# A change to a kernel

A Trainium2 kernel in Tile. Each change is traced through the code before it is run; then its result is given, and at the end why.

## The inputs

From the reference program:

~~~python
D_MODEL = 1024
BATCH = 1
SEQ = 512
DEPTH = 2
ATT_HEAD_DIM = 64
ATT_WIDTH = D_MODEL // 2
ATT_HEADS = ATT_WIDTH // ATT_HEAD_DIM
Q_BLOCK = 128
LRU_WIDTH = D_MODEL
LRU_BLOCK_DIM = 64
LRU_BLOCKS = LRU_WIDTH // LRU_BLOCK_DIM
LRU_CONV = 4
LRU_C = 8.0
RWKV_HEAD_DIM = 64
RWKV_WIDTH = D_MODEL // 2
RWKV_HEADS = RWKV_WIDTH // RWKV_HEAD_DIM
DECAY_LORA = 64
AAA_LORA = 64
GATE_LORA = 128
RWKV_GN_EPS = 64e-5
D_FF = ((8 * D_MODEL // 3 + 127) // 128) * 128
N_BRANCH = 3
N_SUB = 3
N_ADA = 3 * N_SUB
LN_EPS = 1e-5
DEEPNORM_ALPHA = (2 * DEPTH) ** 0.25
DEEPNORM_BETA = (8 * DEPTH) ** -0.25
ATT_COLS = 3 * ATT_WIDTH + ATT_HEADS
LRU_COLS = 2 * LRU_WIDTH
RWKV_COLS = 3 * RWKV_WIDTH + DECAY_LORA + AAA_LORA + GATE_LORA
GATE_COLS = N_BRANCH * D_MODEL
D_IN = ATT_COLS + LRU_COLS + RWKV_COLS + GATE_COLS
kernel_name = "hybrid_fox_rglru_rwkv7_macaron_deepnorm"
~~~

The reference program's inputs, by name, type and shape:

~~~text
x: float32 [1, 512, 1024]
c: float32 [1, 1024]
ada_w: float32 [2, 1024, 9216]
ada_b: float32 [2, 9216]
ln_g: float32 [2, 3, 1024]
ln_b: float32 [2, 3, 1024]
ffn_up: float32 [2, 2, 1024, 5632]
ffn_down: float32 [2, 2, 2816, 1024]
w_in: float32 [2, 1024, 8456]
fox_f_bias: float32 [2, 8]
lru_conv_w: float32 [2, 4, 1024]
lru_conv_b: float32 [2, 1024]
lru_ga_w: float32 [2, 16, 64, 64]
lru_ga_b: float32 [2, 1024]
lru_gx_w: float32 [2, 16, 64, 64]
lru_gx_b: float32 [2, 1024]
lru_lambda: float32 [2, 1024]
rwkv_mu: float32 [2, 1792]
rwkv_w0: float32 [2, 512]
rwkv_w2: float32 [2, 64, 512]
rwkv_a0: float32 [2, 512]
rwkv_a2: float32 [2, 64, 512]
rwkv_g2: float32 [2, 128, 512]
rwkv_k_k: float32 [2, 512]
rwkv_k_a: float32 [2, 512]
rwkv_r_k: float32 [2, 8, 64]
rwkv_gn_w: float32 [2, 512]
rwkv_gn_b: float32 [2, 512]
w_proj_a: float32 [2, 512, 1024]
w_proj_b: float32 [2, 1024, 1024]
w_proj_c: float32 [2, 512, 1024]
w_out: float32 [2, 1024, 1024]
~~~

## The kernel

This version passes the check below. Parts that the changes do not touch are left out, as marked.

~~~python
import math
from contextlib import ExitStack
import concourse.bass as bass
import concourse.tile as tile
from concourse import mybir
from concourse._compat import with_exitstack
from concourse.masks import make_identity
F32 = mybir.dt.float32
F32R = mybir.dt.float32r
AF = mybir.ActivationFunctionType
ALU = mybir.AluOpType
PSUM = bass.MemoryType.PSUM
P = 128
S = 512
D = 1024
DFF = 2816
NT = S // P
KB = D // P
ALPHA = 4 ** 0.25
LN_EPS = 1e-5
U8 = mybir.dt.uint8
I32 = mybir.dt.int32
H = 8
DH = 64
NC = S // 64
WBASE = {"raw": 3, "hi": 4}
WEXT = {"raw": 0, "hi": 5}
BANKS = {"g": 2, "s": 3, "r": 2, "c": 1}
WIDE = {"g": "ggrr", "s": "sssc"}
CHUNKS = (4, 4, 4, 5, 5)
EXPC = math.exp(-0.5)
GN_EPS = 64e-5
LRU_C = 8.0
O_ATT, O_LRU, O_RWKV, O_GATE = 0, 1544, 3592, 5384
VECS = [("lru_conv_w", 32), ("lru_conv_b", 8), ("lru_ga_b", 8), ("lru_gx_b", 8), ("lru_lambda", 8),
        ("rwkv_mu", 14), ("rwkv_w0", 4), ("rwkv_a0", 4), ("rwkv_k_k", 4), ("rwkv_k_a", 4), ("rwkv_r_k", 4),
        ("rwkv_gn_w", 4), ("rwkv_gn_b", 4)]
class Trunk:
    def __init__(self, ctx, tc, a, out):
        self.tc, self.nc, self.a, self.out = tc, tc.nc, a, out
        self.bg = []
        self.n = 0
        self.on_pool = False
        self.wmode, self.wcount = "all", {"raw": -1, "hi": -1}
        self.cp = ctx.enter_context(tc.tile_pool(name="const", bufs=1))
        self.wp = ctx.enter_context(tc.tile_pool(name="weights", bufs=1))
        self.sp = ctx.enter_context(tc.tile_pool(name="small", bufs=3))
        self.pp = ctx.enter_context(tc.tile_pool(name="psum", bufs=1, space=PSUM))
        self.wide, self.turn = True, {"g": -1, "s": -1}
        self.dp = ctx.enter_context(tc.tile_pool(name="spill", bufs=1, space=bass.MemoryType.DRAM))
        self.xs = self.dp.tile([S, D], F32, name="xspill")
        nc, cp = self.nc, self.cp
        self.hhi = cp.tile([P, KB, S], F32R, name="hhi")
        self.hlo = cp.tile([P, KB, S], F32R, name="hlo")
        self.ident = cp.tile([P, P], F32, name="ident")
        make_identity(nc, self.ident)
        self.ones = cp.tile([P, P], F32, name="ones")
        nc.vector.memset(self.ones, 1.0)
        self.mhalf = cp.tile([P, 8], F32, name="mhalf")
        nc.vector.memset(self.mhalf, -0.5)
        self.masks()
    def masks(self):
        nc, cp = self.nc, self.cp
        with self.tc.tile_pool(name="mk", bufs=1) as mp:
            s = mp.tile([P, 64], I32, name="mk_s")
            t = mp.tile([P, 64], I32, name="mk_t")
            x = mp.tile([P, 64], I32, name="mk_x")
            e = mp.tile([P, 64], I32, name="mk_e")
            f = mp.tile([P, 64], I32, name="mk_f")
            nc.gpsimd.iota(s, pattern=[[0, 64]], base=0, channel_multiplier=1)
            nc.gpsimd.iota(t, pattern=[[1, 64]], base=0, channel_multiplier=0)
            nc.vector.tensor_scalar(out=s, in0=s, scalar1=63, scalar2=None, op0=ALU.bitwise_and)
            nc.vector.tensor_tensor(out=x, in0=s, in1=t, op=ALU.bitwise_xor)
            self.mq = cp.tile([P, 6, 64], U8, name="mq")
            self.mt = cp.tile([P, 6, 64], U8, name="mt")
            for l in range(6):
                nc.vector.tensor_scalar(out=e, in0=x, scalar1=l, scalar2=None, op0=ALU.arith_shift_right)
                nc.vector.tensor_scalar(out=e, in0=e, scalar1=1, scalar2=None, op0=ALU.is_equal)
                for pos, m in ((t, self.mq), (s, self.mt)):
                    nc.vector.tensor_scalar(out=f, in0=pos, scalar1=l, scalar2=1, op0=ALU.arith_shift_right,
                                            op1=ALU.bitwise_and)
                    nc.vector.tensor_tensor(out=f, in0=f, in1=e, op=ALU.bitwise_and)
                    nc.vector.tensor_copy(m[:, l, :], f)
            nc.vector.tensor_tensor(out=e, in0=t, in1=s, op=ALU.is_gt)
            nc.vector.tensor_tensor(out=f, in0=t, in1=s, op=ALU.is_ge)
            self.amask = cp.tile([P, 2, P], F32, name="amask")
            for par in range(2):
                r0, a0 = (0, 64) if par == 0 else (64, 0)
                nc.vector.tensor_copy(self.amask[:, par, r0 : r0 + 64], f)
                nc.vector.tensor_copy(self.amask[:, par, a0 : a0 + 64], e)
        self.id64 = cp.tile([P, 64], F32, name="id64")
        nc.vector.tensor_copy(self.id64[0:64], self.ident[0:64, 0:64])
        nc.vector.tensor_copy(self.id64[64:P], self.ident[64:P, 64:P])
        self.hones = cp.tile([P, P], F32, name="hones")
        nc.vector.memset(self.hones, 0.0)
        nc.vector.memset(self.hones[0:64, 0:64], 1.0)
        nc.vector.memset(self.hones[64:P, 64:P], 1.0)
        self.causal = cp.tile([P, P], F32, name="causal")
        nc.vector.memset(self.causal, 0.0)
        nc.gpsimd.affine_select(out=self.causal, in_=self.causal, pattern=[[-1, P]], compare_op=ALU.is_ge,
                                fill=-1e30, base=0, channel_multiplier=1)
    def nm(self, s):
        self.n += 1
        return f"{s}_{self.n}"
    def ps(self, tag):
        if self.wide:
            self.turn[tag] = i = (self.turn[tag] + 1) % 4
            tag = WIDE[tag][i]
        return self.pp.tile([P, 512], F32, tag=tag, bufs=BANKS[tag], name=self.nm("p" + tag))
    def open_res(self):
        self.res = ExitStack()
        self.lp = self.res.enter_context(self.tc.tile_pool(name=self.nm("res"), bufs=1, reuse_waits="tile"))
        self.xt = self.lp.tile([P, NT, D], F32, name=self.nm("xt"))
        self.gb = self.lp.tile([P, D], F32, name=self.nm("gb"))
        self.lng = self.lp.tile([P, D], F32, name=self.nm("lng"))
        self.lnb = self.lp.tile([P, D], F32, name=self.nm("lnb"))
    def slot(self, kind):
        nb, ne = WBASE[kind], WEXT[kind]
        if self.wmode == "base" or not ne:
            return self.wp, nb
        if self.wmode == "ext":
            return self.we, ne
        i = self.wcount[kind] = (self.wcount[kind] + 1) % (nb + ne)
        return (self.wp, nb) if i < nb else (self.we, ne)
    def open_we(self):
        self.wes = ExitStack()
        self.we = self.wes.enter_context(self.tc.tile_pool(name=self.nm("we"), bufs=1, reuse_waits="tile"))
    def raw(self, *aps):
        pool, n = self.slot("raw")
        t = pool.tile([P, 2048], F32, tag="raw", bufs=n, name=self.nm("raw"))
        views, o = [], 0
        for ap in aps:
            k, c = ap.shape[1], ap.shape[2]
            v = t[:, o : o + k * c].rearrange("p (k c) -> p k c", k=k)
            self.nc.sync.dma_start(out=v, in_=ap)
            views.append(v)
            o += k * c
        return views
    def split_w(self, v, pool=None, bufs=None):
        k, c = v.shape[1], v.shape[2]
        if pool is None:
            pool, bufs = self.slot("hi")
        hi = pool.tile([P, k, c], F32R, tag="hi", bufs=bufs, name=self.nm("hi"))
        lo = pool.tile([P, k, c], F32R, tag="lo", bufs=bufs, name=self.nm("lo"))
        self.nc.scalar.activation(hi, v, AF.Copy)
        eng = self.nc.gpsimd if self.on_pool else self.nc.vector
        eng.tensor_tensor(out=lo, in0=v, in1=hi.bitcast(F32), op=ALU.subtract)
        return hi, lo
    def mm3(self, ps, lhi, llo, rhi, rlo, start, stop):
        mm = self.nc.tensor.matmul
        mm(out=ps, lhsT=lhi, rhs=rhi, start=start, stop=False)
        mm(out=ps, lhsT=lhi, rhs=rlo, start=False, stop=False)
        mm(out=ps, lhsT=llo, rhs=rhi, start=False, stop=stop)
    def bg_step(self, n=1):
        for _ in range(n):
            while self.bg:
                try:
                    next(self.bg[0])
                    break
                except StopIteration:
                    self.bg.pop(0)
            if not self.bg:
                return
    def bg_drain(self):
        while self.bg:
            self.bg_step()
    def load_c(self):
        nc = self.nc
        c8 = self.lp.tile([P, D], F32, tag="tmp", bufs=1, name="c8")[0:KB, 0:P]
        nc.sync.dma_start(out=c8, in_=self.a["c"].rearrange("o (k p) -> (o k) p", p=P))
        ps = self.ps("s")
        nc.tensor.transpose(ps[:, 0:KB], c8, self.ident[0:KB, 0:KB])
        self.cact = self.cp.tile([P, KB], F32, name="cact")
        nc.scalar.activation(self.cact, ps[:, 0:KB], AF.Silu)
    def ada(self, l, v, dst, const, op):
        nc = self.nc
        w = self.a["ada_w"][l, :, v * D : (v + 1) * D].rearrange("(k p) f -> p k f", p=P)
        acc = self.wp.tile([P, D], F32, tag="acc", bufs=1, name=self.nm("acc"))
        nc.gpsimd.memset(acc, 0.0)
        nc.sync.dma_start(out=acc[0:1, :], in_=self.a["ada_b"][l : l + 1, v * D : (v + 1) * D])
        for kk in range(KB // 2):
            (r,) = self.raw(w[:, 2 * kk : 2 * kk + 2, :])
            for i in range(2):
                k = 2 * kk + i
                nc.vector.scalar_tensor_tensor(out=acc, in0=r[:, i, :], scalar=self.cact[:, k : k + 1], in1=acc,
                                               op0=ALU.mult, op1=ALU.add)
            yield
        ps = self.ps("s")
        for k in range(KB):
            nc.tensor.matmul(out=ps[:, k : k + 1], lhsT=acc[:, k * P : (k + 1) * P],
                             rhs=self.ones[:, 0:1], start=True, stop=True)
        nc.vector.tensor_scalar(out=dst, in0=ps[:, 0:KB], scalar1=const, scalar2=None, op0=op)
        yield
    def spread(self, g):
        for h in range(2):
            ps = self.ps("s")
            for i in range(4):
                k = 4 * h + i
                self.nc.tensor.matmul(out=ps[:, i * P : (i + 1) * P], lhsT=g[:, k : k + 1].to_broadcast([P, P]),
                                      rhs=self.ident, start=True, stop=True)
            self.nc.vector.tensor_copy(self.gb[:, h * 512 : (h + 1) * 512], ps)
    def col(self, name):
        return self.cp.tile([P, KB], F32, tag=name, bufs=2, name=self.nm(name))
    def rstd(self, ssum, n, eps):
        w = ssum.shape[1]
        v = self.sp.tile([P, w], F32, tag=f"var{w}", bufs=3 if w == 1 else 2, name=self.nm("var"))
        self.nc.vector.tensor_scalar(out=v, in0=ssum, scalar1=1.0 / n, scalar2=eps, op0=ALU.mult, op1=ALU.add)
        r = self.sp.tile([P, w], F32, tag=f"rstd{w}", bufs=3 if w == 1 else 2, name=self.nm("rstd"))
        self.nc.gpsimd.tensor_tensor(out=r, in0=v, in1=self.mhalf[:, 0:w], op=ALU.pow)
        return r
    def stats(self, x, s):
        nc = self.nc
        nm = self.sp.tile([P, 1], F32, tag="nm", name=self.nm("nm"))
        nc.vector.tensor_scalar(out=nm, in0=s, scalar1=-1.0 / D, scalar2=None, op0=ALU.mult)
        junk = self.lp.tile([P, D], F32, tag="xn", bufs=2, name=self.nm("junk"))
        ss = self.sp.tile([P, 1], F32, tag="ss", name=self.nm("ss"))
        nc.scalar.activation(junk, x, AF.Square, bias=nm, accum_out=ss)
        return nm, self.rstd(ss, D, LN_EPS)
    def modulate(self, t, s, sub):
        self.affine(t, self.normed(t, s), *self.mods[sub])
    def normed(self, t, s, tag="s"):
        nc = self.nc
        x = self.xt[:, t, :]
        nm, r = self.stats(x, s)
        nr = self.sp.tile([P, 1], F32, tag="nr", name=self.nm("nr"))
        nc.vector.tensor_tensor(out=nr, in0=nm, in1=r, op=ALU.mult)
        xn = self.lp.tile([P, D], F32, tag="xn", bufs=2, name=self.nm("xn"))
        nc.scalar.activation(xn, x, AF.Identity, bias=nr, scale=r)
        pss = [self.ps(tag), self.ps(tag)]
        for k in range(KB):
            nc.tensor.transpose(pss[k // 4][:, k % 4 * P : (k % 4 + 1) * P], xn[:, k * P : (k + 1) * P], self.ident)
        return pss
    def affine(self, t, pss, sc1, sh, g):
        nc = self.nc
        hf = self.lp.tile([P, KB, P], F32, tag="hf", bufs=1, name=self.nm("hf"))
        for k in range(KB):
            src = pss[k // 4][:, k % 4 * P : (k % 4 + 1) * P]
            if k < 4:
                nc.scalar.activation(hf[:, k, :], src, AF.Identity, bias=sh[:, k : k + 1], scale=sc1[:, k : k + 1])
            else:
                nc.vector.tensor_scalar(out=hf[:, k, :], in0=src, scalar1=sc1[:, k : k + 1],
                                        scalar2=sh[:, k : k + 1], op0=ALU.mult, op1=ALU.add)
        hi = self.hhi[:, :, t * P : (t + 1) * P]
        nc.scalar.activation(hi, hf, AF.Copy)
        nc.vector.tensor_tensor(out=self.hlo[:, :, t * P : (t + 1) * P], in0=hf, in1=hi.bitcast(F32),
                                op=ALU.subtract)
    def load_ln(self, l, s):
        nc = self.nc
        nc.sync.dma_start(out=self.lng, in_=self.a["ln_g"][l, s : s + 1, :].broadcast_to([P, D]))
        nc.sync.dma_start(out=self.lnb, in_=self.a["ln_b"][l, s : s + 1, :].broadcast_to([P, D]))
    def finish(self, t, pss, nxt, add_alpha):
        nc = self.nc
        x = self.xt[:, t, :]
        tmp = self.lp.tile([P, D], F32, tag="tmp", bufs=1, name=self.nm("tmp"))
        s2 = self.sp.tile([P, 2], F32, tag="s2", name=self.nm("s2"))
        for h in range(2):
            c = slice(h * 512, (h + 1) * 512)
            nc.vector.tensor_tensor(out=tmp[:, c], in0=pss[h], in1=self.gb[:, c], op=ALU.mult)
            nc.vector.scalar_tensor_tensor(out=x[:, c], in0=x[:, c], scalar=add_alpha, in1=tmp[:, c],
                                           op0=ALU.mult, op1=ALU.add, accum_out=s2[:, h : h + 1])
        s = self.sp.tile([P, 1], F32, tag="s", name=self.nm("s"))
        nc.vector.tensor_tensor(out=s, in0=s2[:, 0:1], in1=s2[:, 1:2], op=ALU.add)
        nm, r = self.stats(x, s)
        nc.vector.scalar_tensor_tensor(out=tmp, in0=x, scalar=nm, in1=self.lng, op0=ALU.add, op1=ALU.mult)
        s = self.sp.tile([P, 1], F32, tag="s", name=self.nm("s"))
        nc.vector.scalar_tensor_tensor(out=x, in0=tmp, scalar=r, in1=self.lnb, op0=ALU.mult, op1=ALU.add,
                                       accum_out=s)
        if nxt is None:
            nc.sync.dma_start(out=self.out[t * P : (t + 1) * P, :], in_=x)
        else:
            if nxt[1] == 1:
                nc.sync.dma_start(out=self.xs[t * P : (t + 1) * P, :], in_=x)
            self.modulate(t, s, nxt)
    def token_major(self, acc, lhs, rhs, first, last, kbs, by_tile, then=None):
        todo = [(t, k) for t in range(NT) for k in kbs] if by_tile else [(t, k) for k in kbs for t in range(NT)]
        for t, k in todo:
            tk = slice(t * P, (t + 1) * P)
            (ahi, alo), (whi, wlo) = lhs(k), rhs(k)
            for h in range(2):
                c = slice(h * 512, (h + 1) * 512)
                self.mm3(acc[t][h], ahi[:, tk], alo[:, tk], whi[:, 0, c], wlo[:, 0, c], k == first, k == last)
            if by_tile and k == last and t:
                then(t - 1)
        if by_tile:
            then(NT - 1)
    def accumulators(self, early):
        tags = [early] * 2 + ["g" if early == "s" else "s"] * 2
        return [[self.ps(tag), self.ps(tag)] for tag in tags]
    def ffn(self, l, f, sub, nxt):
        nc = self.nc
        up = self.a["ffn_up"][l, f].rearrange("(k p) f -> p k f", p=P)
        down = self.a["ffn_down"][l, f].rearrange("(k p) f -> p k f", p=P)
        with self.tc.tile_pool(name=self.nm("ffn"), bufs=1, reuse_waits="tile") as fp:
            def up_load(b, n):
                u, g = (up[:, :, o + b * P : o + (b + n) * P] for o in (0, DFF))
                if n == 2:
                    (u,), (g,) = self.raw(u), self.raw(g)
                else:
                    u, g = self.raw(u, g)
                return [[r[:, :, i * P : (i + 1) * P] for r in (u, g)] for i in range(n)]
            def up_mm(pss, ws, a, b):
                for ps, w in zip(pss, ws):
                    self.gemm_part(ps, w, a, b)
            def up_act(pss, hi, lo):
                su = fp.tile([P, S], F32, tag="su", bufs=2, name=self.nm("su"))
                nc.scalar.activation(su, pss[0], AF.Silu)
                nc.vector.tensor_tensor(out=su, in0=pss[1], in1=su, op=ALU.mult)
                self.split_act(su, hi, lo)
            b0 = 0
            for c, n in enumerate(CHUNKS):
# ... lines 311 to 314 left out
                ahi = fp.tile([P, n, S], F32R, tag="ahi", name=self.nm("ahi"))
                alo = fp.tile([P, n, S], F32R, tag="alo", name=self.nm("alo"))
                j = 0
                if c == 0:
                    self.wmode = "base"
                    todo = []
                    for i, r in enumerate(up_load(0, 2) + up_load(2, 1)):
                        pss = [self.ps("s" if i == 2 else "g") for _ in range(2)]
                        todo.append((pss, [self.split_w(w) for w in r]))
                        up_mm(*todo[i], 0, 256)
                    for i, (pss, ws) in enumerate(todo):
                        up_mm(pss, ws, 256, S)
                        up_act(pss, ahi[:, i, :], alo[:, i, :])
                    j = 3
                    self.wmode = "all"
                while j < n:
                    m = min(2, n - j)
                    for i, r in enumerate(up_load(b0 + j, m)):
                        pss = [self.ps("g"), self.ps("g")]
                        up_mm(pss, [self.split_w(w) for w in r], 0, S)
                        up_act(pss, ahi[:, j + i, :], alo[:, j + i, :])
                        if c:
                            self.bg_step()
                    j += m
                if c == 0:
                    while (l, sub) not in self.ready:
                        self.bg_step()
                    self.spread(self.mods[l, sub][2])
                if c == 1:
                    self.load_ln(l, sub)
                if last:
                    self.bg_drain()
                    self.wmode = "ext"
                acc = self.accumulators("s" if last else "g")
                ws = []
                for j in range(0, n, 2):
                    m = min(2, n - j)
                    (r,) = self.raw(down[:, b0 + j : b0 + j + m, :])
                    for i in range(m):
                        if last and j + i == WEXT["hi"]:
                            self.wmode = "base"
                        ws.append(self.split_w(r[:, i : i + 1, :]))
                lhs, rhs = (lambda k: (ahi[:, k, :], alo[:, k, :])), (lambda k: ws[k])
                tail = 0 if last else n - 2
                def evict(t):
                    x = self.xt[:, t, :]
                    tmp = self.lp.tile([P, D], F32, tag="tmp", bufs=1, name=self.nm("tmp"))
                    for h in range(2):
                        cc = slice(h * 512, (h + 1) * 512)
                        nc.vector.tensor_tensor(out=tmp[:, cc], in0=acc[t][h], in1=self.gb[:, cc], op=ALU.mult)
                        nc.vector.scalar_tensor_tensor(out=x[:, cc], in0=x[:, cc], scalar=ALPHA if c == 0 else 1.0,
                                                       in1=tmp[:, cc], op0=ALU.mult, op1=ALU.add)
                self.token_major(acc, lhs, rhs, 0, n - 1, range(tail), False)
                self.token_major(acc, lhs, rhs, 0, n - 1, range(tail, n), True,
                                 (lambda t: self.finish(t, acc[t], nxt, 1.0)) if last else evict)
                b0 += n
            self.wmode = "base"
    def load_vecs(self, l):
        nc, cp = self.nc, self.cp
        rows = sum(n for _, n in VECS)
        vcol = cp.tile([P, rows], F32, tag="vcol", bufs=2, name=self.nm("vcol"))
        self.voff = {}
        t = self.lp.tile([P, D], F32, tag="tmp", bufs=1, name=self.nm("vrow"))[0:rows, 0:P]
        o = 0
        for name, n in VECS:
            src = self.a[name][l]
            if name == "lru_conv_w":
                src = src.rearrange("j (n p) -> (j n) p", p=P)
            elif name == "rwkv_r_k":
                src = src.rearrange("(n h) d -> n (h d)", h=2)
            else:
                src = src.rearrange("(n p) -> n p", p=P)
            nc.scalar.dma_start(out=t[o : o + n, :], in_=src)
            self.voff[name] = o
            o += n
        ps = self.ps("s")
        nc.tensor.transpose(ps[:, 0:rows], t, self.ident[0:rows, 0:rows])
        nc.vector.tensor_copy(vcol, ps[:, 0:rows])
        omu = cp.tile([P, 14], F32, tag="omu", bufs=2, name=self.nm("omu"))
        oka = cp.tile([P, 4], F32, tag="oka", bufs=2, name=self.nm("oka"))
        for dst, name, n in ((omu, "rwkv_mu", 14), (oka, "rwkv_k_a", 4)):
            o = self.voff[name]
            nc.vector.tensor_scalar(out=dst, in0=vcol[:, o : o + n], scalar1=-1.0, scalar2=1.0, op0=ALU.mult, op1=ALU.add)
        self.vecs[l] = (vcol, omu, oka)
        yield
    def vec(self, name, i, n=1):
        o = self.voff[name] + i
        return self.vcol[:, o : o + n]
    def softplus_neg(self, y, pool, tag):
        nc = self.nc
        shape = list(y.shape)
        T = lambda n: pool.tile(shape, F32, tag=tag + n, name=self.nm(tag + n))
        e, z, w, p = T("e"), T("z"), T("w"), T("p")
        nc.scalar.activation(e, y, AF.Abs)
        nc.scalar.activation(e, e, AF.Exp, scale=-1.0)
        nc.vector.tensor_scalar(out=z, in0=e, scalar1=2.0, scalar2=None, op0=ALU.add)
        nc.vector.reciprocal(z, z)
        nc.vector.tensor_tensor(out=z, in0=z, in1=e, op=ALU.mult)
        nc.vector.tensor_tensor(out=w, in0=z, in1=z, op=ALU.mult)
        nc.vector.tensor_scalar(out=p, in0=w, scalar1=2.0 / 17, scalar2=2.0 / 15, op0=ALU.mult, op1=ALU.add)
        for k in (13, 11, 9, 7, 5, 3, 1):
            nc.vector.tensor_tensor(out=p, in0=p, in1=w, op=ALU.mult)
            nc.vector.tensor_scalar(out=p, in0=p, scalar1=2.0 / k, scalar2=None, op0=ALU.add)
        nc.vector.tensor_tensor(out=p, in0=p, in1=z, op=ALU.mult)
        nc.vector.tensor_scalar(out=e, in0=y, scalar1=-1.0, scalar2=0.0, op0=ALU.mult, op1=ALU.max)
        nc.vector.tensor_tensor(out=p, in0=p, in1=e, op=ALU.add)
        return p
    def gemm_fm(self, w, ps):
        self.gemm_part(ps, self.split_w(w), 0, S)
    def gemm_part(self, ps, ws, a, b):
        hi, lo = ws
        for k in range(KB):
            self.mm3(ps[:, a:b], hi[:, k, :], lo[:, k, :], self.hhi[:, k, a:b], self.hlo[:, k, a:b], k == 0, k == KB - 1)
    def shift(self, ps, i, dst):
        nc = self.nc
        nc.scalar.activation(dst, ps, AF.Copy, scale=self.omu[:, i : i + 1])
        nc.vector.scalar_tensor_tensor(out=dst[:, 1:S], in0=ps[:, 0 : S - 1], scalar=self.vec("rwkv_mu", i),
                                       in1=dst[:, 1:S], op0=ALU.mult, op1=ALU.add)
    def split_act(self, src, hi, lo):
        self.nc.scalar.activation(hi, src, AF.Copy)
        self.nc.vector.tensor_tensor(out=lo, in0=src, in1=hi.bitcast(F32), op=ALU.subtract)
    def rwkv_pair(self, l, p, rp):
        nc = self.nc
        V = lambda name: self.vec("rwkv_" + name, p)
        Z = lambda n: rp.tile([P, S], F32, tag="z", bufs=7, name=self.nm(n))
        T1 = lambda n, shape: rp.tile(shape, F32, tag=n, bufs=1, name=self.nm(n))
# ... lines 441 to 454 left out
        L = Z("L")
# ... lines 456 to 473 left out
        rn = self.sp.tile([P, 8], F32, tag="rn", bufs=2, name=self.nm("rn"))
# ... lines 475 to 484 left out
        AR = T1("AR", [P, NT, 4, 64])
# ... lines 486 to 495 left out
        pc = self.sp.tile([P, NC], F32, tag="pc", bufs=2, name=self.nm("pc"))
# ... lines 497 to 512 left out
        UV = T1("UV", [P, NC, P])
# ... lines 514 to 520 left out
        KT = T1("KT", [P, NC, P])
# ... lines 522 to 532 left out
        AM = T1("AM", [P, 2, NC, P])
# ... lines 534 to 548 left out
        Q = T1("Q", [P, 8, 64])
        T, Y = (Z(n).rearrange("p (u c) -> p u c", u=8) for n in "TY")
        for m in (Q, T):
            nc.gpsimd.tensor_copy(m, self.id64.unsqueeze(1).to_broadcast([P, 8, 64]))
        HV = ((slice(0, 64), 1, 0), (slice(64, P), 0, 64))
        def xt(half, u):
            r, par, c0 = HV[half]
            return AM[r, u // 4, 2 * (u % 4) + par, c0 : c0 + 64]
        def rounds(lhs, rhs):
            ps = [self.ps("r"), self.ps("r")]
            for u in range(8):
                for half in range(2):
                    r = HV[half][0]
                    mm(out=ps[half][r, u * 64 : (u + 1) * 64], lhsT=lhs(half, u), rhs=rhs(half, u), start=True, stop=True)
            return [ps[half][HV[half][0]].rearrange("p (u c) -> p u c", u=8) for half in range(2)]
        def pred(dst, mask, src):
            for half in range(2):
                r = HV[half][0]
                nc.vector.copy_predicated(dst[r], mask[r].unsqueeze(1).to_broadcast([64, 8, 64]), src[half])
        of = lambda m: (lambda half, u: m[HV[half][0], u, :])
# ... lines 569 to 621 left out
        sm = self.sp.tile([P, 8], F32, tag="gsum", bufs=2, name=self.nm("gsum"))
# ... lines 623 to 628 left out
        sv = self.sp.tile([P, 8], F32, tag="gvar", bufs=2, name=self.nm("gvar"))
# ... lines 630 to 633 left out
        py = self.ps("r")
# ... lines 635 to 637 left out
        act(o, py, AF.Identity, bias=V("gn_b"), scale=V("gn_w"))
# ... lines 639 to 643 left out
    def fox_prelude(self, l, ap):
        nc = self.nc
        (w,) = self.raw(self.w_in[:, :, 1536:1544])
        hi, lo = self.split_w(w)
        fb = ap.tile([P, H], F32, tag="fbias", name=self.nm("fbias"))
# ... lines 649 to 652 left out
        yf = ap.tile([H, S], F32, tag="nF", name=self.nm("yf"))
# ... lines 654 to 657 left out
        y = ap.tile([P, NT, H], F32, tag="fy", name=self.nm("fy"))
        nc.vector.tensor_tensor(out=y, in0=ps[:, 0 : NT * H].rearrange("p (t h) -> p t h", t=NT),
                                in1=fb.unsqueeze(1).to_broadcast([P, NT, H]), op=ALU.add)
        sp = self.softplus_neg(y, ap, "fsp")
# ... lines 662 to 664 left out
        nF = ap.tile([H, S], F32, tag="nF", name=self.nm("nF"))
# ... lines 666 to 669 left out
    def fox_pair(self, l, p, ap):
        nc = self.nc
        mm = nc.tensor.matmul
        qs = ap.tile([P, S], F32, tag="q", bufs=1, name=self.nm("q"))
        ks = ap.tile([P, S], F32, tag="k", bufs=1, name=self.nm("k"))
        vs = ap.tile([P, NT, P], F32, tag="v", bufs=1, name=self.nm("v"))
# ... lines 676 to 679 left out
        vf = ap.tile([P, S], F32, tag="e", bufs=2, name=self.nm("vf"))
# ... lines 681 to 686 left out
        ot = ap.tile([P, NT, P], F32, tag="ot", bufs=1, name=self.nm("ot"))
        for hh in range(2):
# ... lines 689 to 692 left out
            fb = ap.tile([P, S], F32, tag="fb", bufs=1, name=self.nm("fb"))
            nc.scalar.activation(fb, pf, AF.Copy)
            fm = ap.tile([P, NT, P], F32, tag="fm", bufs=1, name=self.nm("fm"))
# ... lines 696 to 698 left out
            for i in range(NT):
# ... lines 700 to 702 left out
                e = ap.tile([P, S], F32, tag="e", bufs=2, name=self.nm("e"))
                m = self.sp.tile([P, 2], F32, tag="mx", name=self.nm("mx"))
# ... lines 705 to 711 left out
                nm = self.sp.tile([P, 1], F32, tag="nmx", name=self.nm("nmx"))
                nc.vector.tensor_scalar(out=nm, in0=last, scalar1=-1.0, scalar2=None, op0=ALU.mult)
                rs = self.sp.tile([P, 1], F32, tag="rsum", name=self.nm("rsum"))
# ... lines 715 to 720 left out
                et = ap.tile([P, S], F32, tag="et", bufs=2, name=self.nm("et"))
# ... lines 722 to 726 left out
                for j in range(i + 1):
                    mm(out=po[:, 0:64], lhsT=et[:, j * P : (j + 1) * P], rhs=vs[:, j, hh * 64 : hh * 64 + 64],
                       start=j == 0, stop=j == i)
                nc.vector.tensor_scalar(out=ot[:, i, hh * 64 : hh * 64 + 64], in0=po[:, 0:64], scalar1=rs, scalar2=None,
                                        op0=ALU.mult)
                yield 0.25 * (i + 1)
        po = self.ps("s")
        for t in range(NT):
            nc.tensor.transpose(po[:, t * P : (t + 1) * P], ot[:, t, :], self.ident)
        nc.scalar.activation(self.aout[:, p, :], po, AF.Copy)
        yield 0.5
    def mix_branches(self, l):
# ... lines 739 to 741 left out
        with self.tc.tile_pool(name=self.nm("rk"), bufs=1, reuse_waits="tile") as rp:
            self.reset = rp.tile([P, S], F32, tag="reset", name=self.nm("reset"))
            nc.gpsimd.memset(self.reset, 1.0)
            nc.gpsimd.memset(self.reset.rearrange("p (c t) -> p c t", c=NC)[:, :, 0:1], 0.0)
            self.lora = rp.tile([P, S], F32, tag="lora", name=self.nm("lora"))
            self.sgl = rp.tile([P, S], F32, tag="sgl", name=self.nm("sgl"))
            self.pend, self.early = {}, {}
            first = (("wl", 0), ("gl", 0), ("k", 0), ("aq", 0))
            for i, key in enumerate(first):
                ps = self.ps("g" if i < 2 else "s")
                self.early[key] = (ps, self.split_w(self.wcols(*key)))
                self.gemm_part(*self.early[key], 0, 256)
            for key in first:
                self.gemm_part(*self.early[key], 256, S)
            for i, dst in ((0, self.lora), (1, self.sgl)):
                self.shift(self.gemm(("wl", "gl")[i], 0), 12 + i, dst)
            nc.scalar.activation(self.lora[0:64, :], self.lora[0:64, :], AF.Tanh)
            nc.scalar.activation(self.sgl, self.sgl, AF.Sigmoid)
            A = (x for p in range(4) for x in self.rwkv_pair(l, p, rp))
            na, steps = 0, 4 * 37
            done, total = 0.0, 4 * 28.0 + 8 * 12.3
            for B in (self.fox(l), self.lru(l)):
                for cost in B:
                    done += cost
                    while na < steps * done / total:
                        next(A, None)
                        na += 1
            for _ in A:
                na += 1
            self.asteps = na
    def rcol(self, key, p):
        o = {"k": O_RWKV + 512, "r": O_RWKV, "v": O_RWKV + 1024, "wl": O_RWKV + 1536, "gl": O_RWKV + 1664,
             "aq": 0, "ak": 512, "av": 1024}[key] + p * P
        return self.w_in[:, :, o : o + P]
    def wcols(self, key, p):
        if (key, p) not in self.pend:
            other = {"k": ("r", p), "aq": ("ak", p), "v": ("v", p + 1), "av": ("av", p + 1), "wl": ("gl", 0)}[key]
            self.pend[key, p], self.pend[other] = self.raw(self.rcol(key, p), self.rcol(*other))
        return self.pend.pop((key, p))
    def gemm(self, key, p):
        if (key, p) in self.early:
            return self.early.pop((key, p))[0]
        ps = self.ps("g")
        self.gemm_part(ps, self.split_w(self.wcols(key, p)), 0, S)
        return ps
    def fox(self, l):
        with self.tc.tile_pool(name=self.nm("at"), bufs=1, reuse_waits="tile") as ap:
            self.fox_prelude(l, ap)
            yield 3.0
            for p in range(4):
                yield from self.fox_pair(l, p, ap)
    def lru(self, l):
        nc = self.nc
        act, tt, stt = nc.scalar.activation, nc.vector.tensor_tensor, nc.vector.scalar_tensor_tensor
        with self.tc.tile_pool(name=self.nm("lru"), bufs=1, reuse_waits="tile") as lp:
            bd = []
            for name in ("lru_ga_w", "lru_gx_w"):
                t = lp.tile([P, KB, P], F32, tag=name, name=self.nm(name))
                nc.gpsimd.memset(t, 0.0)
                src = self.a[name][l].rearrange("(j h) i o -> h i j o", h=2)
                for hh in range(2):
                    r = slice(64 * hh, 64 * hh + 64)
                    nc.scalar.dma_start(out=t[r, :, r], in_=src[hh])
                bd.append(t)
            tiny = lp.tile([P, 1], F32, tag="tiny", name=self.nm("tiny"))
            nc.vector.memset(tiny, 1e-35)
            sp = self.softplus_neg(self.vec("lru_lambda", 0, 8), lp, "lsp")
            cn = lp.tile([P, 8], F32, tag="cn", name=self.nm("cn"))
            nc.vector.tensor_scalar(out=cn, in0=sp, scalar1=-LRU_C, scalar2=None, op0=ALU.mult)
            cpos = lp.tile([P, 8], F32, tag="cpos", name=self.nm("cpos"))
            nc.vector.tensor_scalar(out=cpos, in0=sp, scalar1=LRU_C, scalar2=None, op0=ALU.mult)
            Z = lambda n: lp.tile([P, S], F32, tag="z", bufs=7, name=self.nm(n))
            for j in range(KB):
# ... lines 815 to 827 left out
                pr, pi = self.ps("s"), self.ps("s")
                nc.tensor.matmul(out=pr, lhsT=bd[0][:, j, :], rhs=xc, start=True, stop=True)
                nc.tensor.matmul(out=pi, lhsT=bd[1][:, j, :], rhs=xc, start=True, stop=True)
                r, i, a, th = Z("r"), Z("i"), Z("a"), Z("th")
                act(r, pr, AF.Sigmoid, bias=self.vec("lru_ga_b", j))
# ... lines 833 to 847 left out
    def mix_merge(self, l):
# ... lines 849 to 851 left out
        with self.tc.tile_pool(name=self.nm("mg"), bufs=1, reuse_waits="tile") as mp:
            m = mp.tile([P, KB, S], F32, tag="m", name=self.nm("m"))
            for b, (wp, n, src) in enumerate(br):
                wp = wp[l].rearrange("(k p) f -> p k f", p=P)
                hi = [mp.tile([P, S], F32R, tag="ohi", bufs=8, name=self.nm("ohi")) for k in range(n)]
                lo = [mp.tile([P, S], F32R, tag="olo", bufs=8, name=self.nm("olo")) for k in range(n)]
                for k in range(n):
                    self.split_act(src[:, k, :], hi[k], lo[k])
                for jj in range(0, KB, 2):
                    c2 = slice(jj * P, (jj + 2) * P)
                    (wg,) = self.raw(self.w_in[:, :, O_GATE + b * D + jj * P : O_GATE + b * D + (jj + 2) * P])
                    (wo,) = self.raw(wp[:, :, c2])
                    for i in range(2):
                        j = jj + i
# ... lines 866 to 868 left out
                        g = mp.tile([P, S], F32, tag="gate", bufs=3, name=self.nm("gate"))
# ... lines 870 to 874 left out
                        if b == 0:
                            nc.vector.tensor_tensor(out=m[:, j, :], in0=po, in1=g, op=ALU.mult)
                        else:
                            nc.vector.tensor_tensor(out=g, in0=po, in1=g, op=ALU.mult)
                            nc.vector.tensor_tensor(out=m[:, j, :], in0=m[:, j, :], in1=g, op=ALU.add)
                        self.bg_step()
            for j in range(KB):
                self.split_act(m[:, j, :], self.hhi[:, j, :], self.hlo[:, j, :])
    def mixer(self, l, nxt):
# ... lines 884 to 887 left out
        with self.tc.tile_pool(name=self.nm("mix"), bufs=1, reuse_waits="tile") as self.mp:
            T = lambda n, k: self.mp.tile([P, k, S], F32, tag=n, name=self.nm(n))
# ... lines 890 to 893 left out
        self.open_we()
        self.load_ln(l, 1)
        for t in range(NT):
            nc.scalar.dma_start(out=self.xt[:, t, :], in_=self.xs[t * P : (t + 1) * P, :])
        wo = self.a["w_out"][l].rearrange("(k p) f -> p k f", p=P)
        self.bg_drain()
        self.spread(self.mods[l, 1][2])
        self.wmode = "ext"
        with self.tc.tile_pool(name=self.nm("wx"), bufs=1, reuse_waits="tile") as xp:
            acc = self.accumulators("s")
            ws = []
            for k in range(0, KB, 2):
                (r,) = self.raw(wo[:, k : k + 2, :])
                ws += [self.split_w(r[:, i : i + 1, :], *((xp, KB - WEXT["hi"]) if k + i >= WEXT["hi"] else ()))
                       for i in range(2)]
            self.token_major(acc, lambda k: (self.hhi[:, k, :], self.hlo[:, k, :]), lambda k: ws[k], 0, KB - 1,
                             range(KB), True, lambda t: self.finish(t, acc[t], nxt, ALPHA))
        self.wmode = "base"
    def ada_job(self, l, sub):
        sh, sc1, g = self.col("sh"), self.col("sc1"), self.col("gate")
        yield from self.ada(l, 3 * sub, sh, 0.0, ALU.add)
        yield from self.ada(l, 3 * sub + 1, sc1, 1.0, ALU.add)
        self.mods[l, sub] = (sc1, sh, g)
        yield from self.ada(l, 3 * sub + 2, g, 1.0 if sub == 1 else 0.5, ALU.mult)
        self.ready.add((l, sub))
    def run(self, plan):
        nc = self.nc
        self.mods, self.ready, self.vecs = {}, set(), {}
        self.open_res()
        self.open_we()
        for t in range(NT):
            nc.scalar.dma_start(out=self.xt[:, t, :], in_=self.a["x"][0, t * P : (t + 1) * P, :])
        self.load_c()
        self.bg.append(self.ada_job(*plan[0]))
        pss = []
        for t in range(NT):
            if t == 3:
                while plan[0] not in self.mods:
                    self.bg_step()
            s = self.sp.tile([P, 1], F32, tag="s", name=self.nm("s"))
            nc.vector.tensor_reduce(out=s, in_=self.xt[:, t, :], op=ALU.add, axis=mybir.AxisListType.X)
            if t < 3:
                pss.append(self.normed(t, s, "sgg"[t]))
            else:
                for u in range(3):
                    self.affine(u, pss[u], *self.mods[plan[0]])
                self.modulate(t, s, plan[0])
            if plan[0][1] == 1:
                nc.sync.dma_start(out=self.xs[t * P : (t + 1) * P, :], in_=self.xt[:, t, :])
        if plan[0][1] == 1:
            for _ in self.load_vecs(plan[0][0]):
                pass
        for i, (l, sub) in enumerate(plan):
            nxt = plan[i + 1] if i + 1 < len(plan) else None
            if nxt:
                if nxt[1] == 1:
                    self.bg.append(self.load_vecs(nxt[0]))
                self.bg.append(self.ada_job(*nxt))
            if sub == 1:
                self.wes.close()
                self.res.close()
                self.mixer(l, nxt)
            else:
                self.ffn(l, sub // 2, sub, nxt)
        self.wes.close()
        self.res.close()
_INS = ["x", "c", "ada_w", "ada_b", "ln_g", "ln_b", "ffn_up", "ffn_down", "w_in", "fox_f_bias",
        "lru_conv_w", "lru_conv_b", "lru_ga_w", "lru_ga_b", "lru_gx_w", "lru_gx_b", "lru_lambda",
        "rwkv_mu", "rwkv_w0", "rwkv_w2", "rwkv_a0", "rwkv_a2", "rwkv_g2", "rwkv_k_k", "rwkv_k_a", "rwkv_r_k",
        "rwkv_gn_w", "rwkv_gn_b", "w_proj_a", "w_proj_b", "w_proj_c", "w_out"]
DEPTH = 2
PLAN = [(l, s) for l in range(DEPTH) for s in range(3)]
@with_exitstack
def trunk(ctx: ExitStack, tc: tile.TileContext, a, out, plan=PLAN):
    Trunk(ctx, tc, a, out).run(plan)
def kernel(**inputs):
    import numpy as np
    import concourse.bacc as bacc
    from concourse.bass_utils import run_bass_kernel_spmd
    nc = bacc.Bacc("TRN2", target_bir_lowering=False, num_devices=1)
    arrays, a = {}, {}
    for name in _INS:
        v = np.ascontiguousarray(inputs[name])
        arrays[f"in_{name}_dram"] = v
        a[name] = nc.dram_tensor(f"in_{name}_dram", v.shape, mybir.dt.from_np(v.dtype), kind="ExternalInput").ap()
    out = nc.dram_tensor("out_0_dram", (S, D), F32, kind="ExternalOutput").ap()
    with tile.TileContext(nc) as tc:
        trunk(tc, a, out)
    r = run_bass_kernel_spmd(nc, [arrays], core_ids=[0])
    return r.results[0]["out_0_dram"].reshape(1, S, D)
~~~

## The check

Each version is built for the chip and then run in the instruction-level simulator with its race detector on. The run must end, and the outputs must be finite and agree with the reference within bounds. A version can fail by a data race, a semaphore race, a deadlock, NaN or inf, wrong values, a read of memory that it has not written, or a refusal by the build. The simulator fills memory that was never written with NaN and refuses most reads of bytes that still belong to an earlier tile. Tile gives a tile its slot at its first write; tiles of one tag take their slots in the order in which the code first writes them, while other ready work may be reordered; a deadlock over slots is found when the kernel is built.

## Change 1, to the kernel above

~~~diff
--- before.py
+++ after.py
@@ -58,7 +58,6 @@
         nc.vector.memset(self.ones, 1.0)
         self.mhalf = cp.tile([P, 8], F32, name="mhalf")
         nc.vector.memset(self.mhalf, -0.5)
-        self.masks()
     def masks(self):
         nc, cp = self.nc, self.cp
         with self.tc.tile_pool(name="mk", bufs=1) as mp:
@@ -172,12 +171,14 @@
         nc.tensor.transpose(ps[:, 0:KB], c8, self.ident[0:KB, 0:KB])
         self.cact = self.cp.tile([P, KB], F32, name="cact")
         nc.scalar.activation(self.cact, ps[:, 0:KB], AF.Silu)
-    def ada(self, l, v, dst, const, op):
+    def ada_start(self, l, v, acc):
+        self.nc.gpsimd.memset(acc, 0.0)
+        self.nc.scalar.dma_start(out=acc[0:1, :], in_=self.a["ada_b"][l : l + 1, v * D : (v + 1) * D])
+        return acc
+    def ada(self, l, v, dst, const, op, acc=None):
         nc = self.nc
         w = self.a["ada_w"][l, :, v * D : (v + 1) * D].rearrange("(k p) f -> p k f", p=P)
-        acc = self.wp.tile([P, D], F32, tag="acc", bufs=1, name=self.nm("acc"))
-        nc.gpsimd.memset(acc, 0.0)
-        nc.sync.dma_start(out=acc[0:1, :], in_=self.a["ada_b"][l : l + 1, v * D : (v + 1) * D])
+        acc = self.ada_start(l, v, self.wp.tile([P, D], F32, tag="acc", bufs=1, name=self.nm("acc"))) if acc is None else acc
         for kk in range(KB // 2):
             (r,) = self.raw(w[:, 2 * kk : 2 * kk + 2, :])
             for i in range(2):
@@ -909,10 +910,10 @@
             self.token_major(acc, lambda k: (self.hhi[:, k, :], self.hlo[:, k, :]), lambda k: ws[k], 0, KB - 1,
                              range(KB), True, lambda t: self.finish(t, acc[t], nxt, ALPHA))
         self.wmode = "base"
-    def ada_job(self, l, sub):
+    def ada_job(self, l, sub, accs=(None, None)):
         sh, sc1, g = self.col("sh"), self.col("sc1"), self.col("gate")
-        yield from self.ada(l, 3 * sub, sh, 0.0, ALU.add)
-        yield from self.ada(l, 3 * sub + 1, sc1, 1.0, ALU.add)
+        yield from self.ada(l, 3 * sub, sh, 0.0, ALU.add, accs[0])
+        yield from self.ada(l, 3 * sub + 1, sc1, 1.0, ALU.add, accs[1])
         self.mods[l, sub] = (sc1, sh, g)
         yield from self.ada(l, 3 * sub + 2, g, 1.0 if sub == 1 else 0.5, ALU.mult)
         self.ready.add((l, sub))
@@ -921,28 +922,29 @@
         self.mods, self.ready, self.vecs = {}, set(), {}
         self.open_res()
         self.open_we()
-        for t in range(NT):
-            nc.scalar.dma_start(out=self.xt[:, t, :], in_=self.a["x"][0, t * P : (t + 1) * P, :])
+        l, sub = plan[0]
         self.load_c()
-        self.bg.append(self.ada_job(*plan[0]))
+        accs = [self.ada_start(l, 3 * sub + i, self.lp.tile([P, D], F32, tag=tag, bufs=1, name=self.nm("acc")))
+                for i, tag in enumerate(("tmp", "hf"))]
+        for t in range(NT):
+            nc.sync.dma_start(out=self.xt[:, t, :], in_=self.a["x"][0, t * P : (t + 1) * P, :])
         pss = []
         for t in range(NT):
-            if t == 3:
-                while plan[0] not in self.mods:
-                    self.bg_step()
             s = self.sp.tile([P, 1], F32, tag="s", name=self.nm("s"))
-            nc.vector.tensor_reduce(out=s, in_=self.xt[:, t, :], op=ALU.add, axis=mybir.AxisListType.X)
-            if t < 3:
-                pss.append(self.normed(t, s, "sgg"[t]))
-            else:
-                for u in range(3):
-                    self.affine(u, pss[u], *self.mods[plan[0]])
-                self.modulate(t, s, plan[0])
-            if plan[0][1] == 1:
+            junk = self.lp.tile([P, D], F32, tag="xn", bufs=2, name=self.nm("junk"))
+            nc.scalar.activation(junk, self.xt[:, t, :], AF.Copy, accum_out=s)
+            pss.append(self.normed(t, s, "sggs"[t]))
+        self.bg.append(self.ada_job(l, sub, accs))
+        while plan[0] not in self.mods:
+            self.bg_step()
+        for t in range(NT):
+            self.affine(t, pss[t], *self.mods[plan[0]])
+            if sub == 1:
                 nc.sync.dma_start(out=self.xs[t * P : (t + 1) * P, :], in_=self.xt[:, t, :])
-        if plan[0][1] == 1:
-            for _ in self.load_vecs(plan[0][0]):
+        if sub == 1:
+            for _ in self.load_vecs(l):
                 pass
+        self.masks()
         for i, (l, sub) in enumerate(plan):
             nxt = plan[i + 1] if i + 1 < len(plan) else None
             if nxt:
~~~

### Trace

1. The hunks.
- `__init__`: the call `self.masks()` is removed.
- `ada`: the memset and bias DMA move to `ada_start`, with the DMA now on `nc.scalar`. An `acc` may be passed in; otherwise tag "acc" in `wp` is used.
- `ada_job`: `accs[0]` goes to the `sh` vector and `accs[1]` to the `sc1` vector.
- `run`: `load_c` comes first. Two accumulators [P, D] F32 are made in `lp` under tags "tmp" and "hf" (bufs 1). The x loads move to `nc.sync`. The row sum becomes an ACT Copy with `accum_out=s` into a new "xn" tile. All four `normed` calls, with tags "sggs", come before the ada job. All four `affine` calls follow. `masks()` comes last.

2. PSUM slots at the start. `self.wide` is True and `turn` starts at -1 for both tags. `WIDE["s"] = "sssc"`, `WIDE["g"] = "ggrr"`, `BANKS` gives s 3, c 1, g 2, r 2, so 8 banks in all. The calls in code order:
- `load_c`: `ps("s")`, turn 0, tag s, tile S1. It is written by the transpose and read by the Silu into `cact`, then released.
- t=0, `normed(0, s, "s")`: turns 1 and 2, tag s, tiles S2 and S3.
- t=1, "g": turns 0 and 1, tag g, tiles G1 and G2.
- t=2, "g": turns 2 and 3, tag r, tiles R1 and R2.
- t=3, "s": turn 3, tag c, tile C1; then turn 0, tag s, tile S4. S4 takes the slot S1 gave up.

After t=3 the live tiles are S2, S3, S4, G1, G2, R1, R2 and C1, which is all eight banks.

3. Who releases them? `normed` only writes: `nc.tensor.transpose(pss[k // 4][:, ...], xn[...], self.ident)`. The only reader is `affine`, through `src = pss[k // 4][...]`:
- for k<4, `activation(hf[:, k, :], src, AF.Identity, bias=sh[:, k : k + 1], scale=sc1[:, k : k + 1])`;
- for k≥4, `tensor_scalar(... scalar1=sc1[...], scalar2=sh[...])`.

Every reading instruction needs both `sh` and `sc1`. So S2 (t=0, k 0..3), S3 (t=0, k 4..7) and S4 (t=3, k 4..7) stay live until both vectors exist.

4. Where `sh` comes from. `ada(l, 0, sh, ...)` runs four `raw` trips, then `ps = self.ps("s")`. That is turn 1, tag s, tile S5. Eight matmuls write `ps[:, k : k + 1]`, and `tensor_scalar(out=dst, in0=ps[:, 0:KB], ...)` writes `sh`. Does S5 find a slot?
- Tag s has `bufs=3`.
- First writes within the tag follow code order: S1, S2, S3, S4, S5. The scheduler therefore cannot place S5's first matmul ahead of S4's first transpose.
- When S5 is first written, S2, S3 and S4 hold the three slots.
- Each of them is released only after `affine` reads, which need `sh`, which needs S5.

The other tags cannot lend a bank, since slots are shared by tag and those banks are held until `affine` too. The cycle is: S5's matmul waits for an s slot, the slot waits for `affine`, `affine` waits for `sh`, and `sh` waits for S5's matmul.

5. Cross-check against the passing version. There "sgg" held S2, S3, G1, G2, R1 and R2. The `sh` tile came at turn 3, tag c, a free bank. The `sc1` tile came at turn 0, tag s, in S1's freed slot. `modulate(3, ...)` was written after the three `affine` calls. The two spare banks that served ada are exactly those that the fourth letter of "sggs" now occupies. The counts agree with `BANKS`, and the cycle of step 4 is new and holds on every schedule. The `sc1` tile, turn 2, is also tag s and is stuck behind the same three slots.

6. Tag "tmp". `c8` is written by the DMA in `load_c` and read by the transpose. `accs[0]` is first written by `nc.gpsimd.memset(acc, 0.0)`, which waits for the release of `c8`. The transpose needs only `c8` and `ident`, so that wait ends. The next "tmp" tile is in `load_vecs` or `evict`, after the ada matmuls have read `accs[0]`. This tag adds no cycle of its own.

7. Tag "hf". `accs[1]` is [P, 1024] F32, 4096 bytes per partition, the same as `hf` [P, 8, 128] F32, so the slot does not grow. The first `hf` in `affine` waits for the release of `accs[1]` after the `sc1` matmuls. `affine` needs `sc1` anyway, so the wait points the same way as the data.

8. `ada_start`. The memset covers all 128 partitions, and the DMA then overwrites `acc[0:1, :]`. Tile orders the two writes and the later `scalar_tensor_tensor` read. It is a plain F32-to-F32 copy from DRAM on the ACT queue, with no cast or accumulate. The Trainium skill page "DMA: Bandwidth & Descriptors" allows plain copies from that queue. The first such DMA waits on the memset, which waits on the `c8` transpose; that chain needs nothing from ACT. The `g` vector passes no `acc` and uses tag "acc" in `wp`, written by the memset before any read.

9. The new row sum. `activation(junk, xt[:, t, :], AF.Copy, accum_out=s)` has SBUF operands and no bias. Tag "xn" has bufs 2 and now sees three tiles per trip: the new junk, the `stats` junk, and `xn`.
- t=0: the new junk and the `stats` junk take both slots. Neither has a reader, so both are released at once and `xn` gets a slot.
- t=1: the junk tiles pass through the other slot while the transposes read `xn`.
- t=3: the same pattern; the transposes need C1 and S4, both obtainable by step 2.

Tag "s" in `sp` has 3 slots for 4 tiles. Each is read by the `nm` instruction of its own trip, so the fourth gets a slot. The Trainium skill does not say whether the builder accepts an accumulator output on Copy; no printed line shows a refusal.

10. The moved `masks()`. It defines `mq`, `mt`, `amask`, `id64`, `hones` and `causal`. The printed startup code uses only `ident`, `ones`, `mhalf` and `cact`, which are still made before use. The printed readers (`self.id64` in `rwkv_pair`) are traced in the plan loop after the call. Pool "mk" adds 5 × 256 = 1280 bytes per partition while `res` and `we` are open, and the later ffn pool is far larger. `cp` now receives tiles after other pools have opened, as `cact` and `col` already do. Other readers of the masks lie in lines left out.

11. The x loads on `nc.sync` come after the `c8` load and before the `raw` loads. Each is waited on through Tile's dependency on `xt`, and none depends on PSUM.

12. Weighing. Steps 6 to 11 show no fault in the printed lines. Steps 2 to 5 show a slot cycle on PSUM tag s: three tiles are held until `sh` exists, and `sh` needs a fourth. The cycle is independent of timing and should be found when the kernel is built, before any value is computed. A refusal of the Copy with `accum_out` is merely possible and ranks below it. The forecast is a deadlock.

Verdict before the run: it deadlocks (chance of passing: 4 in 100).

### Result

The version deadlocked.

~~~text
DeadlockException: Deadlock detected!
Tile acc_155_1082 (needed by I-1083, InstMemset from kernel.py::175) is waiting for a slot of tag 'acc' of pool 'weights' (bufs=1); all of that tag's slots are held by acc_67_266.
Tile vrow_113_833 (needed by I-834, InstDMACopy from kernel.py::388) is waiting for a slot of tag 'tmp' of pool 'res_1' (bufs=1); all of that tag's slots are held by acc_8_97.
Tile ps_61_230 (needed by I-231, InstMatmult from kernel.py::191) is waiting for a slot of tag 's' of pool 'psum' (bufs=3); all of that tag's slots are held by ps_19_123, ps_20_124, ps_53_202.
Tile hi_93_529 (needed by I-531, InstActivation from kernel.py::144) is waiting for a slot of tag 'hi' of pool 'weights' (bufs=4); all of that tag's slots are held by hi_81_413, hi_83_417, hi_87_471, hi_89_475.
Tile raw_132_884 (needed by I-885, InstDMACopy from kernel.py::134) is waiting for a slot of tag 'raw' of pool 'weights' (bufs=3); all of that tag's slots are held by raw_100_744, raw_127_874, raw_78_408.
If the tiles on a line above must be live at the same time, raise bufs= for their tag or give some of them another tag.
  line 982, in kernel: with tile.TileContext(nc) as tc:
~~~

## Trying a fix

Step 4 found this cycle. ps_61_230, the matmul output of `ada` at line 191, needs an "s" slot. ps_19_123 and ps_20_124 (trip 0) and ps_53_202 (trip 3, the fourth letter of "sggs") hold all three until `affine`; the other lines name queued tiles.

~~~diff
--- before.py
+++ after.py
@@ -931,14 +931,17 @@
         pss = []
         for t in range(NT):
+            if t == 3:
+                self.bg.append(self.ada_job(l, sub, accs))
+                while plan[0] not in self.mods:
+                    self.bg_step()
+                for u in range(3):
+                    self.affine(u, pss[u], *self.mods[plan[0]])
             s = self.sp.tile([P, 1], F32, tag="s", name=self.nm("s"))
             junk = self.lp.tile([P, D], F32, tag="xn", bufs=2, name=self.nm("junk"))
             nc.scalar.activation(junk, self.xt[:, t, :], AF.Copy, accum_out=s)
             pss.append(self.normed(t, s, "sggs"[t]))
-        self.bg.append(self.ada_job(l, sub, accs))
-        while plan[0] not in self.mods:
-            self.bg_step()
-        for t in range(NT):
-            self.affine(t, pss[t], *self.mods[plan[0]])
-            if sub == 1:
+        self.affine(3, pss[3], *self.mods[plan[0]])
+        if sub == 1:
+            for t in range(NT):
                 nc.sync.dma_start(out=self.xs[t * P : (t + 1) * P, :], in_=self.xt[:, t, :])
         if sub == 1:
~~~

Six banks now wait for `affine`. The `sh` output takes the free "c" bank and the `sc1` output the "s" slot that `load_c` released. Trip 3 is written after three `affine` calls, so its two "s" tiles find slots. Early accumulators, ACT row sums, sync loads and late masks stay. The "tmp", "hf" and "xn" waits all end. A fault in the Copy with `accum_out` or the late mask pool could still show, but seems unlikely. Chance of passing: 88 in 100.

The patched version passed the check.

The pass confirms that the slot cycle is gone in the build and that the outputs agree in the simulator; the patched version was not run on a chip. The patch cures the fault for the check. It gives up one part of the change: the row sum, `normed` and transposes of the fourth tile are written after `ada_job` and three `affine` calls. No hunk was tested alone.

## Why change 1 failed

The rule is the message's: more tiles of a tag must be live at once than the tag has slots. It decides the case because the tile that would lead to a release is itself first in line for a slot of that tag. Before the change, the `if t < 3` branch stopped at "sgg", and `while plan[0] not in self.mods` ran before the fourth `normed`, so bank c and one s slot stayed open to `ada`.

On a chip. The build stops while the instructions are being ordered, so no program exists and nothing reaches a chip.

The trace in hindsight. Step 4 decided it, on the bank count of step 2 and the readers found in step 3. Step 5's account of the two spare banks is what the patched version restores. Step 9's doubt about `AF.Copy` with `accum_out=s` is settled for the build and the simulator, since the patched version keeps that line. Step 9 was wrong to call the Trainium skill silent: its page "ScalarE: Activation LUTs" states that an ACTIVATE can give an accumulator output and that a plain copy runs on this engine. The "tmp", "hf", `ada_start` and `masks()` changes of steps 6, 7, 8 and 10 also stand in the patched version. Step 10 rested partly on left-out readers of the masks and said so.

To carry over. When producer work is hoisted ahead of a background job, count the tiles held per tag, in SBUF as well as in PSUM, following any tag rotation call by call. Check that the job which produces their readers' operands can still get a slot of its own tag.
